# A change to a kernel

A Trainium2 kernel in Tile. Each change is traced through the code before it is run; then its result is given, and at the end why.

## The inputs

From the reference program:

~~~python
D_MODEL = 1024
BATCH = 1
SEQ = 1024
DEPTH = 2
SB_HEADS = 8
SB_HEAD_DIM = 64
SB_WIDTH = SB_HEADS * SB_HEAD_DIM
RET_HEADS = 4
RET_HEAD_DIM = 128
RET_WIDTH = RET_HEADS * RET_HEAD_DIM
EVEN_IN = 3 * SB_WIDTH + 4 * RET_WIDTH
GLA_HEADS = 4
GLA_DK = 128
GLA_DV = 256
GLA_K_WIDTH = GLA_HEADS * GLA_DK
GLA_V_WIDTH = GLA_HEADS * GLA_DV
GLA_GATE_RANK = 16
GLA_GATE_TAU = 16.0
ODD_IN = 2 * GLA_K_WIDTH + 2 * GLA_V_WIDTH + GLA_GATE_RANK
D_FF = 2816
CONV_WIDTH = 3
Q_BLOCK = 128
RET_CHUNK = 128
GLA_CHUNK = 64
ROPE_BASE = 10000.0
EPS = 1e-6
N_EVEN = (DEPTH + 1) // 2
N_ODD = DEPTH // 2
kernel_name = "hybrid_stickbreak_retention_gla_convffn"
_drawn_inputs = setup_inputs
def setup_inputs(seed: int = 0) -> dict:
    key = jax.random.key(seed)
    ks = jax.random.split(key, 20)
    f32 = jnp.float32
    def nrm(k, shape, scale):
        return jax.random.normal(k, shape, f32) * scale
    return {
        'x': nrm(ks[0], (BATCH, SEQ, D_MODEL), 1.0),
        'mix_norm_g': 1.0 + nrm(ks[1], (DEPTH, D_MODEL), 0.02),
        'even_w_in': nrm(ks[2], (N_EVEN, D_MODEL, EVEN_IN), D_MODEL ** -0.5),
        'sb_q_gain': 1.0 + nrm(ks[3], (N_EVEN, SB_HEAD_DIM), 0.02),
        'sb_k_gain': 1.0 + nrm(ks[4], (N_EVEN, SB_HEAD_DIM), 0.02),
        'ret_out_gain': 1.0 + nrm(ks[5], (N_EVEN, RET_HEAD_DIM), 0.02),
        'even_w_out': nrm(ks[6], (N_EVEN, SB_WIDTH + RET_WIDTH, D_MODEL), (SB_WIDTH + RET_WIDTH) ** -0.5),
        'odd_w_in': nrm(ks[7], (N_ODD, D_MODEL, ODD_IN), D_MODEL ** -0.5),
        'gla_w_alpha': nrm(ks[8], (N_ODD, GLA_GATE_RANK, GLA_K_WIDTH), GLA_GATE_RANK ** -0.5),
        'gla_b_alpha': nrm(ks[9], (N_ODD, GLA_K_WIDTH), 0.1),
        'gla_out_gain': 1.0 + nrm(ks[10], (N_ODD, GLA_DV), 0.02),
        'odd_w_out': nrm(ks[11], (N_ODD, GLA_V_WIDTH, D_MODEL), GLA_V_WIDTH ** -0.5),
        'ffn_norm_g': 1.0 + nrm(ks[12], (DEPTH, D_MODEL), 0.02),
        'ffn_w_up': nrm(ks[13], (DEPTH, D_MODEL, 2 * D_FF), D_MODEL ** -0.5),
        'ffn_conv_w': nrm(ks[14], (DEPTH, CONV_WIDTH, D_FF), CONV_WIDTH ** -0.5),
        'ffn_conv_b': nrm(ks[15], (DEPTH, D_FF), 0.01),
        'ffn_w_down': nrm(ks[16], (DEPTH, D_FF, D_MODEL), D_FF ** -0.5),
    }
def setup_inputs(seed=0):
    import zlib
    import numpy as np
    out = dict(_drawn_inputs(seed))
    spreads = {}
    factors = {'sb_q_gain': 8.0,
     'sb_k_gain': 8.0,
     'ret_out_gain': 4.598,
     'gla_b_alpha': 2.909,
     'gla_out_gain': 6.198,
     'ffn_norm_g': 2.784,
     'ffn_conv_b': 7.837}
    for name, (base, spread) in spreads.items():
        noise = np.random.default_rng([zlib.crc32(name.encode()), seed]).standard_normal(out[name].shape)
        drawn = base * np.exp(spread * noise) if base else spread * noise
        out[name] = __import__('jax').numpy.asarray(drawn.astype(out[name].dtype))
    for name, factor in factors.items():
        out[name] = (out[name] * factor).astype(out[name].dtype)
    return out
~~~

## The kernel

This version passes the check below. Parts that the changes do not touch are left out, as marked.

~~~python
import collections
import contextlib
import functools
import itertools
import numpy as np
import concourse.bass as bass
import concourse.tile as tile
from concourse import mybir
F32 = mybir.dt.float32
F32R = mybir.dt.float32r
BF16 = mybir.dt.bfloat16
AF = mybir.ActivationFunctionType
ALU = mybir.AluOpType
PSUM = bass.MemoryType.PSUM
P = 128
T = 1024
D = 1024
NC = 8
NF = 22
EPS = 1e-6
HALVES = (slice(0, 512), slice(512, 1024))
class Trunk:
# ... lines 23 to 27 left out
    def op(self, p):
        return [self.big[p >= 12].tile([P, 512], F32R, tag=f"s{p}{t}", name="op", bufs=1) for t in "hl"]
    def pj(self, name, tag="pj"):
        return self.psum.tile([P, 512], F32, tag=tag, name=name, bufs=2)
    def stat(self, name, tag="st"):
        return self.psum.tile([P, 512], F32, tag=tag, name=name, bufs=1)
# ... lines 34 to 47 left out
        hi = self.wp.tile([P, 512], F32R, tag="wh", name="wh", bufs=6)[:, :n]
        self.last_hi = nc.scalar.copy(hi, x).ins
        lo = self.wp.tile([P, 512], F32R, tag="wl", name="wl", bufs=6)[:, :n]
# ... lines 51 to 54 left out
    def unit(self, ps, ops, half, c, last=NC - 1):
# ... lines 56 to 58 left out
        hi, lo = ops[c // per]
# ... lines 60 to 63 left out
    def begin(self, gen):
        if gen is not None:
            wait = next(gen, None)
            if wait is not None:
# ... lines 68 to 83 left out
        for (srcs, body), after in zip(units, [u[0] for u in units[1:]] + [then]):
# ... lines 85 to 116 left out
        hi, lo = ws[c // 2]
# ... lines 118 to 145 left out
        nc.vector.tensor_tensor(lo, x, hi.bitcast(F32), op=ALU.subtract)
        ps = self.stat(name)
        nc.tensor.matmul(ps, self.ones_r, hi, start=True, stop=False)
        nc.tensor.matmul(ps, self.ones_r, lo, start=False, stop=True)
# ... lines 150 to 152 left out
        nc.scalar.activation(out, mean, AF.Ln, scale=k, bias=self.eps)
# ... lines 154 to 156 left out
        nc.vector.scalar_tensor_tensor(out if res is None else res, tmp, 1.5, out, op0=ALU.add, op1=ALU.mult)
    def norm_begin(self, pool, bufs=1, tags=("ssum0", "ssum1", "nsq")):
# ... lines 159 to 164 left out
        add = (nc.gpsimd if add_on_pool else nc.vector).tensor_tensor
# ... lines 166 to 183 left out
        hi, lo = [self.xs.tile([P, T], F32R, tag="xs", name=n, bufs=16) for n in ("xhi", "xlo")]
# ... lines 185 to 189 left out
    def norm_end(self, tok, second="O", parts=None):
        nc = self.nc
        self.rstd = self.cp.tile([P, T], F32, tag="rstd", name="rstd", bufs=1)
# ... lines 193 to 215 left out
    def out_left(self, wsrc, d, get, engine, early, third=False):
# ... lines 217 to 224 left out
        def add(o, a, b, op=ALU.subtract):
            nc.gpsimd.tensor_tensor(raw[o], raw[a], raw[b], op=op)
        def sums():
            load("21")
            load("22")
            raw["s2"] = get("s2")
            add("21", "11", "21")
            add("s2", "22", "21")
        load("11")
        if early:
            sums()
# ... lines 236 to 242 left out
        if not early:
            sums()
        if third:
# ... lines 246 to 253 left out
        if not third:
            add("12", "12", "s2")
            yield operand("12")
    def out_lefts(self, wsrc, ds, n, engine=None, early=False, third=False):
        def get(i):
            def f(k):
                if i == 0 and k != "s2" and engine is None and not early:
# ... lines 261 to 264 left out
        ops = [self.out_left(wsrc, d, get(i), engine, early, third) for i, d in enumerate(ds)]
        made = [[], []]
        for _ in range(n):
            for i in range(2):
                made[i].append(next(ops[i]))
        return [itertools.chain(m, o) for m, o in zip(made, ops)]
    def out_sum(self, cat, k, c, engine):
        i, j = c, c + 4
        t1, t2 = HALVES
        x, y, w, z = cat[i][:, t1], cat[i][:, t2], cat[j][:, t1], cat[j][:, t2]
# ... lines 275 to 278 left out
        engine.tensor_tensor(o, a, b, op=ALU.subtract)
    def out_hi(self, cat, k, c):
        i, j = c, c + 4
        b = cat[i if k in (1, 5, 7) else j][:, HALVES[k in (3, 5, 6)]]
        if k not in self.right[c]:
            self.right[c][k] = self.op(self.slot[c, k])
        return self.nc.scalar.copy(self.right[c][k][0], b).ins
    def out_lo(self, cat, k, c, engine):
        i, j = c, c + 4
        b = cat[i if k in (1, 5, 7) else j][:, HALVES[k in (3, 5, 6)]]
        hi, lo = self.right[c][k]
        return engine.tensor_tensor(lo, b, hi.bitcast(F32), op=ALU.subtract).ins
    def out_split(self, cat, k, c, engine):
        return self.out_hi(cat, k, c), self.out_lo(cat, k, c, engine)
# ... lines 293 to 298 left out
    def out_first(self, cat, res, norm, mm, gate):
        nc, tc = self.nc, self.tc
        self.xs.release()
        self.big = [None, tc.alloc_tile_pool(name="big1", bufs=1, side="right", reuse_waits="tile")]
        self.right = [{} for _ in range(4)]
        self.slot = {(c, k): o + c for k, o in ((7, 0), (5, 4), (4, 8), (1, 12), (2, 16), (3, 20), (6, 24))
                     for c in range(4)}
        for k in (1, 2, 3, 6):
            for c in range(4):
                self.right[c][k] = self.op(self.slot[c, k])
# ... lines 309 to 318 stand in the diff
            for _ in mm:
                pass
            for c in range(4):
                H(1, c)
            next(norm)
            for c in range(4):
                L(1, c, g)
            for c in range(3):
# ... lines 327 to 358 stand in the diff
        banks = {}
        begin = {}
        def product(bank, k):
            lefts = [next(o) for o in ops]
# ... lines 363 to 372 stand in the diff
            else:
                order = [(p, c, m) for some in ((cs[:3], cs[3:]) if k == 2 else (cs,))
                         for m in range(3) for c in some for p in range(2)]
            for p, c, m in order:
                left, right = lefts[p][m == 2], self.right[c][k][m == 1]
                nc.tensor.matmul(banks[bank, p], left[:, c * P:(c + 1) * P], right,
                                 start=(start and c == cs[0] and m == 0), stop=(c == cs[-1] and m == 2),
                                 skip_group_check=True)
        def sums(block, bank, end):
            for p, d in enumerate(ds):
                d, s = d + (4 if block[0] == "2" else 0), HALVES[block[1] == "2"]
                if (block, p) not in begin:
                    begin[block, p] = h[d][:, s] if not part else \
                        self.rr.tile([P, 512], F32, tag="rr", name="rr", bufs=8)
                    nc.sync.dma_start(begin[block, p], res[d][:, s])
                x = begin[block, p]
                i = nc.vector.tensor_tensor(h[d][:, s] if end else x, banks[bank, p], x, op=ALU.add)
                self.last_sum = i.ins
        product("x", 1)
        yield
        if third:
# ... lines 394 to 408 stand in the diff
            product("x", 5)
            sums("22", "x", True)
            sums("12", "x", True)
            product("z", 4)
            sums("21", "z", True)
            return
        sums("11", "x", False)
        yield
        product("y", 2)
        if not part:
            sums("11", "y", True)
        product("x", 6)
        sums("21", "x", False)
        yield
        product("z", 7)
        sums("22", "z", False)
        if part:
            sums("11", "y", True)
        yield
        product("x", 5)
        sums("22", "x", True)
        product("z", 4)
        sums("21", "z", True)
        product("x", 3)
        sums("12", "x", True)
    def sb_qk(self, pool, begin=None):
        nc = self.nc
        q, k = [[self.lp.tile([P, T], F32R, tag="L", name="qk", bufs=10) for _ in range(n)] for n in (2, 3)]
        rows = slice(0, 64), slice(64, 128)
        es = [None] * 4
        def split(st, s, ts, key):
            gain = self.cols[:, key:key + 1]
            for hd in range(2):
                own = rows[hd]
                nc.scalar.activation(ts[hd][own, s], st[own], AF.Copy, scale=gain[own])
            for hd in range(2):
                own, other = rows[hd], rows[1 - hd]
                t = ts[hd][own, s]
                low = ts[2][own, s] if key else ts[hd][other, s]
                nc.vector.scalar_tensor_tensor(low, st[own], gain[own], t.bitcast(F32), op0=ALU.mult, op1=ALU.subtract)
            if key:
                for hd in range(2):
                    nc.gpsimd.tensor_copy(ts[hd][rows[1 - hd], s], ts[hd][rows[hd], s])
        def evac(tp, ps):
            if begin and tp > 1:
                e = [begin() for _ in range(2)]
            else:
                e = [pool.tile([P, 512], F32, tag=t, name=t, bufs=2) for t in ("e0", "e1")]
            es[tp] = e[0]
            rt = self.rstd_tok[:, 2 * tp:2 * tp + 2]
            for j in range(2):
                js = slice(j * 256, (j + 1) * 256)
                nc.scalar.activation(e[1][:, js], ps[:, js], AF.Square, scale=rt[:, j:j + 1])
# ... lines 462 to 481 left out
            s = HALVES[tp // 2]
            yield 2
            for i, ts in enumerate((q, k)):
                st = self.stat("st")
                for j in range(4):
                    o = j % 2 * 256 + i * P
                    nc.tensor.transpose(st[:, j * P:(j + 1) * P], es[tp - 1 + j // 2][:, o:o + P], self.ident)
                split(st, s, ts, i)
                yield 3
        return q, k, evac
    def sb_attend(self, q, k, v, vc, cat, pool):
# ... lines 493 to 508 left out
        def weights(z, hd, b, e, end):
            n = e - b
            r = pool.tile([P, 513], F32, tag="r", name="r", bufs=3)
            rest = r[:, :n]
# ... lines 513 to 515 left out
            if e == end:
                first = 1.0
            else:
                first = r[:, n:n + 1]
# ... lines 520 to 528 left out
            tp = self.psum.tile([P, 512], F32, tag="T", name="T", bufs=2)
# ... lines 530 to 538 left out
                ob[0] = self.psum.tile([P, 512], F32, tag="O", name="O", bufs=1)
# ... lines 540 to 571 left out
        rot = self.lp.tile([P, T], F32, tag="L", name="rot", bufs=10)
        def evac(half, ps):
            s = HALVES[half]
            t = pool.tile([P, 512], F32, tag="e0", name="e0", bufs=2)
# ... lines 576 to 581 left out
    def ret_attend(self, h, q, k, v, vc, cat, pool, com):
# ... lines 583 to 586 left out
        kz = self.lp.tile([P, T], F32, tag="L", name="kz", bufs=10)
        for s in HALVES:
            tp = self.psum.tile([P, 512], F32, tag="T", name="kzT", bufs=2)
# ... lines 590 to 592 left out
            nc.scalar.activation(kz[:, s], tp, AF.Copy, scale=zeta)
            yield 1
        state = None
        for half, s in enumerate(HALVES):
            sc = self.psum.tile([P, 512], F32, tag="T", name="sc", bufs=2)
# ... lines 598 to 600 left out
            st = pool.tile([P, 512], F32, tag="st", name="st", bufs=2)
            nc.vector.scalar_tensor_tensor(
                st.rearrange("p (a b) -> p a b", b=P), sc.rearrange("p (a b) -> p a b", b=P), dcol,
                self.causal.unsqueeze(1).broadcast_to([P, 4, P]), op0=ALU.mult, op1=ALU.mult)
            yield 1
            ob = self.psum.tile([P, 512], F32, tag="O", name="ro", bufs=1)
            for j in range(4):
                n = half * 4 + j
# ... lines 609 to 611 left out
                nc.tensor.matmul(ob[:, js], vn, st[:, js], start=True, stop=(n == 0))
# ... lines 613 to 624 left out
            if half == 1:
                self.flush()
            if h == 3 and half == 1:
                sq, o = ob, com.tile([P, 512], F32, tag="e1", name="e1", bufs=2)
                nc.scalar.activation(o, ob, AF.Copy, scale=self.cols[:, 2:3])
                nc.scalar.activation(sq, ob, AF.Square)
            else:
                sq, o = [pool.tile([P, 512], F32, tag=t, name=t, bufs=1) for t in ("e3", "e5")]
                nc.scalar.activation(sq, ob, AF.Square)
                nc.scalar.activation(o, ob, AF.Copy, scale=self.cols[:, 2:3])
            def norm(s=s, sq=sq, o=o, last=(h == 3 and half == 1)):
                hi = com.tile([P, 512], F32R, tag="e0", name="e4h", bufs=2) if last else \
                    pool.tile([P, 512], F32R, tag="e4", name="e4h", bufs=1)
                lo = pool.tile([P, 512], F32R, tag="e2", name="e6", bufs=1)
                nc.scalar.copy(hi, sq)
                nc.vector.tensor_tensor(lo, sq, hi.bitcast(F32), op=ALU.subtract)
                yield 2
                ps = self.stat("rs", "O" if last else "st")
# ... lines 643 to 653 left out
                nc.scalar.activation(e, e, AF.Exp, scale=-0.5)
# ... lines 655 to 664 left out
            if h == 3 and half == 1:
# ... lines 666 to 668 left out
    def gate_products(self):
        ps = [self.pj("pj") for _ in range(2)]
        ops, parts = self.ahead
        for _ in parts:
            pass
        def mms():
            for c in (0, *range(NC - 1, 0, -1)):
                for half in range(2):
                    self.unit(ps[half], ops, half, c, last=1)
                    self.tick()
                yield True
        return ps, mms()
# ... lines 681 to 696 stand in the diff
        self.zeros = pool.tile([P, 1], F32, name="zeros")
        self.ident_bf = pool.tile([P, P], BF16, name="ident_bf")
        self.mneg = pool.tile([P, P], BF16, name="mneg")
        neg = self.wp.tile([P, 512], F32, tag="wr", name="neg", bufs=6)[:, :P]
        nc.sync.dma_start(neg, a["con"][:, 2 * P:])
        nc.vector.tensor_copy(self.ident_bf, self.ident)
        nc.vector.tensor_copy(self.mneg, neg)
        nc.vector.memset(self.zeros, 0.0)
        self.zeros = self.zeros.broadcast_to([P, 512])
    def even_mixer(self, pss, res):
        nc, tc, a = self.nc, self.tc, self.a
        self.pending, self.ahead, self.split_engine = [], None, None
        cat = [self.ap.tile([P, T], F32, tag="ac", name="cat", bufs=8) for _ in range(NC)]
        def values(com, u, tags=()):
            v = com.tile([P, NC, 256], F32, tag="v", name="v", bufs=2)
            def evac(tp, ps):
                for tb in (2 * tp, 2 * tp + 1):
                    nc.scalar.activation(v[:, tb, :], ps[:, tb % 2 * 256:(tb % 2 + 1) * 256], AF.Copy,
                                         scale=self.rstd_tok[:, tb:tb + 1])
            return v, self.project_tok([a["we_v"][u, 0], a["we_v"][u, 1]], evac, tags)
        with tc.tile_pool(name="lp", bufs=1, reuse_waits="tile") as self.lp, \
                tc.tile_pool(name="com", bufs=1, reuse_waits="tile") as com:
            self.mixer_constants(com)
            with tc.tile_pool(name="sb", bufs=1, reuse_waits="tile") as pool:
# ... lines 721 to 731 left out
                def raw_gate(h):
                    def evac(half, ps):
                        c = cat[4 + h][:, HALVES[half]]
                        nc.vector.tensor_tensor(c, ps, self.rstd[:, HALVES[half]], op=ALU.mult)
                        t = com.tile([P, 512], F32, tag="e1", name="sg", bufs=2)
                        self.gate_sig = nc.scalar.activation(t, c, AF.Sigmoid).ins
# ... lines 738 to 745 left out
                for _ in self.work([work], [a["we_t"][8]]):
                    pass
# ... lines 748 to 752 left out
                nc.gpsimd.tensor_tensor(self.cos, self.cos, self.rstd, op=ALU.mult)
                nc.gpsimd.tensor_tensor(self.sin, self.sin, self.rstd, op=ALU.mult)
                for p in range(4):
# ... lines 756 to 770 left out
                    with tc.manual_schedule(engines=self.MANUAL):
                        self.weave(attend, (work, (80, 48, 80, 64)[p]), 72 * P + 24 * self.PAUSE)
                        for _ in work:
                            pass
                v = v[2]
            with tc.tile_pool(name="ret", bufs=1, reuse_waits="tile") as pool:
# ... lines 777 to 800 left out
                group = self.gate(cat, res, com, ps, mm)
# ... lines 802 to 814 left out
        hi, lo = self.right[c][k] = self.op(self.slot[c, k])
        nc.scalar.activation(hi, x, AF.Copy, scale=g)
        nc.vector.scalar_tensor_tensor(lo, x, g, hi.bitcast(F32), op0=ALU.mult, op1=ALU.subtract)
    def gla_split(self, k, c, x, engine):
        nc = self.nc
        hi, lo = self.right[c][k] = self.op(self.slot[c, k])
        i = nc.scalar.copy(hi, x)
        engine.tensor_tensor(lo, x, hi.bitcast(F32), op=ALU.subtract)
        return i.ins
    def gla_mixed(self, c, h):
        t1, t2 = HALVES
        def split(k, x):
            hi, lo = self.right[c][k] = self.op(self.slot[c, k])
            i = self.nc.scalar.copy(hi, x).ins
            self.nc.vector.tensor_tensor(lo, x, hi.bitcast(F32), op=ALU.subtract)
            if k == 6:
                self.t2_hi = i
# ... lines 832 to 840 left out
    def project_pair(self, u, v, fin, pool, s2, ahead=False):
# ... lines 842 to 845 left out
        banks = {}
        def product(bank, k):
            hi, lo = next(ops)
            start = bank not in banks
            if start:
                banks[bank] = self.psum.tile([P, 512], F32, tag="T" if bank == "z" else "pj", name="pp", bufs=2)
            ps = banks[bank]
            for c in range(4):
                bh, bl = self.right[c][k]
                w = slice(c * P, (c + 1) * P)
                nc.tensor.matmul(ps, hi[:, w], bh, start=(start and c == 0), stop=False, skip_group_check=True)
                nc.tensor.matmul(ps, hi[:, w], bl, start=False, stop=False, skip_group_check=True)
                nc.tensor.matmul(ps, lo[:, w], bh, start=False, stop=(c == 3), skip_group_check=True)
            return ps
        def add(x, y, o=None):
# ... lines 861 to 892 left out
    def gla_values(self, s, ops, vt, tags=("pj", "z", "T")):
        nc = self.nc
        banks = {}
        def product(bank, k):
            hi, lo = next(ops)
            start = bank not in banks
            if start:
                tag = tags["xyz".index(bank)]
                banks[bank] = [self.psum.tile([P, 512], F32, tag=tag, name="pv", bufs=2) for _ in range(2)]
            for i in range(4):
                ps = banks[bank][i // 2][:, (i % 2) * 256:(i % 2 + 1) * 256]
                t = slice(i * P, (i + 1) * P)
                for j in range(2):
                    bh, bl = self.right[2 * s + j][k]
                    w = slice(j * 256, (j + 1) * 256)
                    nc.tensor.matmul(ps, bh[:, t], hi[:, w], start=(start and j == 0 and i % 2 == 0), stop=False,
                                     skip_group_check=True)
                    nc.tensor.matmul(ps, bl[:, t], hi[:, w], start=False, stop=False, skip_group_check=True)
                    nc.tensor.matmul(ps, bh[:, t], lo[:, w], start=False, stop=(j == 1), skip_group_check=True)
        def out(bank, t, cols, first=False):
# ... lines 913 to 965 left out
        nc.scalar.activation(ek, ek, AF.Exp, scale=1.0 / 16)
# ... lines 967 to 976 left out
        for _ in self.project_pair(self.a["wod_t"][h], self.a["wod_t"][4 + h], fin, pool, s2):
# ... lines 978 to 995 left out
    def gla_attend(self, h, q, k, v, fac, pool):
# ... lines 997 to 999 left out
        cat = [self.ap.tile([P, T], F32, tag="ac", name="go", bufs=8) for _ in range(2)]
# ... lines 1001 to 1007 left out
        for half, s in enumerate(HALVES):
            sc = self.psum.tile([P, 512], F32, tag="T", name="gsc", bufs=2)
# ... lines 1010 to 1012 left out
            st = pool.tile([P, 512], F32, tag="st", name="gst", bufs=2)
# ... lines 1014 to 1028 left out
                    cb = self.psum.tile([P, 512], F32, tag="O", name="gcb", bufs=1)[:, :256]
# ... lines 1030 to 1039 left out
            sq = self.psum.tile([P, 512], F32, tag="T", name="sq", bufs=2)
# ... lines 1041 to 1054 left out
    def odd_mixer(self, start, dec, outs, res):
# ... lines 1056 to 1092 left out
        for _ in itertools.chain(*mixed[:2]):
            pass
        for _ in itertools.islice(works[0], 2):
            pass
        for _ in itertools.chain(*mixed[2:]):
            pass
        for _ in works[0]:
            pass
        t2_hi = self.t2_hi
        for i, (x, half) in enumerate(self.late):
            with self.tc.issue_after(t2_hi) if i > 1 else contextlib.nullcontext():
                self.square_sum(x, halves=(half,))
# ... lines 1105 to 1116 left out
        nc.scalar.copy(self.walpha, raw)
        nc.gpsimd.tensor_tensor(self.walpha[64:], raw[64:], self.walpha[64:].bitcast(F32), op=ALU.subtract)
# ... lines 1119 to 1123 left out
        nc.vector.tensor_tensor(self.rstd2, self.rstd, self.rstd, op=ALU.mult)
# ... lines 1125 to 1131 left out
        def step(n):
            for _ in itertools.islice(work, n):
                pass
# ... lines 1135 to 1146 left out
        for h in range(4):
# ... lines 1148 to 1152 left out
            if h == 2:
                v.append(self.vp.tile([P, NC, 512], F32, tag="v", name="gv", bufs=1))
                for s in range(2):
                    for _ in self.gla_values(s, self.value_operands(1, s), v[1]):
                        pass
            o = self.gla_attend(h, *e[h], v[h // 2], fac[h], p2)
            gates = self.gla_gates(h, o, p1, s2(), None if h < 3 else later)
            if h < 3:
                for _ in gates:
                    pass
# ... lines 1163 to 1166 left out
        self.lg = pool("lg", "right")
        self.rr = pool("rr", "right")
        cat = []
# ... lines 1170 to 1174 left out
        free = [self.slot[c, k] for k in self.ORDER for c in range(4)]
        old, self.slot = self.right, dict(zip(
# ... lines 1177 to 1179 left out
        new = [{} for _ in range(4)]
        hi, lo = functools.partial(self.out_hi, cat), functools.partial(self.out_lo, cat)
        def split(k, c):
            hi(k, c)
            lo(k, c, nc.gpsimd)
        def product():
            self.right = old
            next(gates)
            self.right = new
        def end():
            x, t = later.pop(0)
# ... lines 1191 to 1199 stand in the diff
        def pull(i):
            while True:
                yield made[i].popleft() if made[i] else next(lefts[i])
        def left():
# ... lines 1204 to 1261 stand in the diff
        p1.release()
        return
    def sums_psum(self, x, g, banks, split):
        nc = self.nc
# ... lines 1266 to 1273 stand in the diff
        yield split(7, b)
        v(b, x[3], gb, a, op0=ALU.mult, op1=ALU.subtract)
        v(a, x[2], gb, a, op0=ALU.mult, op1=ALU.subtract)
        split(5, b)
        yield split(4, a)
    def ffn_direct(self, c, k, h, gi):
        nc = self.nc
        d, s = {1: (c, HALVES[0]), 2: (c + 4, HALVES[0]), 3: (c + 4, HALVES[1])}[k]
        g = self.gains[:, gi * NC + d:gi * NC + d + 1]
        hi, lo = self.right[c][k] = self.op(self.slot[c, k])
        nc.scalar.activation(hi, h[d][:, s], AF.Copy, scale=g)
        nc.vector.scalar_tensor_tensor(lo, h[d][:, s], g, hi.bitcast(F32), op0=ALU.mult, op1=ALU.subtract)
    def ffn_mixed(self, cs, h, gi, banks):
        nc = self.nc
        t1, t2 = HALVES
        def split(c, k, x):
            hi, lo = self.right[c][k] = self.op(self.slot[c, k])
            i = nc.scalar.copy(hi, x)
            j = nc.vector.tensor_tensor(lo, x, hi.bitcast(F32), op=ALU.subtract)
            return i.ins, j.ins
        sums = []
        for c in cs:
            d = gi * NC + c
            g = self.gains[:, d:d + 1], self.gneg[:, 4 * gi - 4 + c:4 * gi - 3 + c], self.gains[:, d + 4:d + 5]
            x = h[c][:, t1], h[c][:, t2], h[c + 4][:, t1], h[c + 4][:, t2]
            sums.append(self.sums_psum(x, g, banks(c), functools.partial(split, c)))
        for _ in range(3):
            last = [next(x) for x in sums][-1]
        return last
# ... lines 1303 to 1313 left out
    def up_operands(self, raw, s2):
# ... lines 1315 to 1318 left out
        g(a21, a11, a21, op=ALU.subtract)
        g(s2, a22, a21, op=ALU.subtract)
# ... lines 1321 to 1325 left out
        g(a12, a12, s2, op=ALU.subtract)
        yield self.operand(a12)
    def put(self, j, k, x):
        nc = self.nc
        t = self.ap.tile([P, T], F32R, tag="ac", name="put", bufs=8)
        hi, lo = t[:, :512], t[:, 512:]
        nc.scalar.copy(hi, x)
        nc.vector.tensor_tensor(lo, x, hi.bitcast(F32), op=ALU.subtract)
        nc.sync.dma_start(self.bsp[j // 2][k], t.bitcast(F32))
    def ffn_up(self, layer, j, pools, first=None, mid=None, squares=None, stats=None):
        nc = self.nc
        cw = self.conv[:, j * 4:j * 4 + 4]
        t1, t2 = HALVES
# ... lines 1339 to 1341 left out
        if first is None:
            s2 = pool.tile([P, 512], F32, tag="s2", name="s2", bufs=1)
            ops = self.up_operands(self.up_weights(layer, j), s2)
        else:
            ops = first
        banks = {}
        lefts = {}
        def product(bank, k, cs=range(4)):
            if k not in lefts:
                lefts[k] = next(ops)
            hi, lo = lefts[k]
            start = bank not in banks
            if start:
                banks[bank] = self.pj("up", ("z", "T")[self.nup % 2])
                self.nup += 1
            ps = banks[bank]
            for c in cs:
                bh, bl = self.right[c][k]
                w = slice(c * P, (c + 1) * P)
                nc.tensor.matmul(ps, hi[:, w], bh, start=(start and c == 0), stop=False, skip_group_check=True)
                nc.tensor.matmul(ps, hi[:, w], bl, start=False, stop=False, skip_group_check=True)
                nc.tensor.matmul(ps, lo[:, w], bh, start=False, stop=(c == 3), skip_group_check=True)
            return ps
# ... lines 1365 to 1368 left out
        if first is not None:
# ... lines 1370 to 1382 left out
        def gate(s, x):
            o = s.start
            us = u[:, 2 + o:514 + o]
            if first is not None and o:
                nc.scalar.copy(us, x)
                x = us
            ev(us, x, self.rstd[:, s], ALU.mult)
            c = self.pj("uc")
            nc.scalar.activation(c, u[:, o:o + 512], AF.Identity, scale=cw[:, 0:1], bias=cw[:, 3:4])
            nc.vector.scalar_tensor_tensor(c, u[:, o + 1:o + 513], cw[:, 1:2], c, op0=ALU.mult, op1=ALU.add)
            nc.vector.scalar_tensor_tensor(c, u[:, o + 2:o + 514], cw[:, 2:3], c, op0=ALU.mult, op1=ALU.add)
            self.silu(c)
            g = pools[1].tile([P, 512], F32, tag="g", name="g", bufs=2)
            ev(g, c, self.rstd[:, s], ALU.mult)
            return g
# ... lines 1398 to 1439 left out
    def load_a(self, g, k, m):
# ... lines 1441 to 1448 left out
        self.nc.sync.dma_start(t, src[:, HALVES[k in ("21", "22")]])
# ... lines 1450 to 1454 left out
        hi, lo = self.dops[g, m, str(k)] = self.op(self.dslot[m, k])
        self.nc.sync.dma_start(hi.bitcast(F32), t[:, :512])
        self.nc.sync.dma_start(lo.bitcast(F32), t[:, 512:])
    def mix_a(self, g, k, m):
        tt = self.nc.gpsimd.tensor_tensor
        a11, a21, a22 = [self.da[g, m, i] for i in ("11", "21", "22")]
        if k == 1:
            tt(a21, a11, a21, op=ALU.subtract)
        else:
            s2 = self.da[g, m, "s2"] = self.da.get((g, m, "s2")) or self.stage_a(g, m, "s2")
            tt(s2, a22, a21, op=ALU.subtract)
    def prep_a(self, g, k, m):
# ... lines 1467 to 1472 left out
        elif k == 3:
            tt(a12, a12, s2, op=ALU.subtract)
# ... lines 1475 to 1479 left out
    def ffn_down(self, h, after, before_last):
        nc = self.nc
        steps = [(g, k) for g in range(len(self.GROUPS)) for k in self.ORDER]
        sets = [("z", "z", "T", "T"), ("pj", "pj", "O", "st")]
        banks = {}
        t1, t2 = HALVES
        target = {1: (0, t1), 2: (0, t1), 6: (4, t1), 7: (4, t2), 5: (4, t2), 4: (4, t1), 3: (0, t2)}
        def multiply(g, k, m, n):
            start, end = m == 0 and k in (1, 2, 7), m == self.GROUPS[g] - 1
            bank = {1: "x", 6: "x", 5: "x", 3: "x", 2: "y", 7: "z", 4: "z"}[k]
            if start:
                tag = sets[(g + (k == 1)) % 2][n]
                banks[bank, n] = self.psum.tile([P, 512], F32, tag=tag, name="dn",
                                                bufs=2 if tag in ("z", "T", "pj") else 1)
            ps = banks[bank, n]
# ... lines 1495 to 1520 left out
    def layer(self, cat, group, wout, res, gi, layer, after, final, bsp, hsp):
# ... lines 1522 to 1528 left out
        if not final:
            self.big[0] = pool("big0", "right")
            for k in (7, 5, 4):
                for c in range(4):
                    self.right[c][k] = self.op(self.slot[c, k])
            h += [self.ap.tile([P, T], F32, tag="ac", name="h", bufs=8) for d in range(NC)]
            lefts, made = list(self.lefts), [collections.deque(), collections.deque()]
            def pull(i):
                while True:
                    yield made[i].popleft() if made[i] else next(lefts[i])
            def make():
                for i in range(2):
# ... lines 1541 to 1576 stand in the diff
                    pass
        begin = self.last_sum
        for _ in self.out_group((2, 3), self.out_lefts(wout, (2, 3), 0, nc.vector), h, res, False):
            pass
        self.rr.release()
        free = [self.slot[c, k] for k in self.ORDER for c in range(4)]
        self.slot = dict(zip([(c, k) for c in range(2) for k in (1, 2, 3, 6, 7, 5, 4)] +
                             [(c, k) for k in (1, 3, 2, 6, 7, 5, 4) for c in (2, 3)], free))
        self.right = [{} for _ in range(4)]
        wk = [pool("wk0"), pool("wk1")]
        s2 = wk[0].tile([P, 512], F32, tag="s2", name="s2", bufs=1)
        ops = self.up_operands(self.up_weights(layer, 0), s2)
        ops = itertools.chain([next(ops) for _ in range(4)], ops)
        self.norm_begin(self.lg, 3, ("glo", "glo", "glo"))
        self.ntmp = [wk[1].tile([P, 512], F32, tag="g", name="nsq", bufs=2) for _ in HALVES] + \
            [self.lg.tile([P, 512], F32, tag="glo", name="nsq", bufs=3)]
        def banks(c):
            if c < 3:
                return self.stat("mx", "O"), self.stat("mx", "st")
            return self.pj("mx"), self.pj("mx")
        for c in range(2):
            with tc.issue_after(begin):
# ... lines 1599 to 1602 left out
                self.ffn_mixed((c,), h, gi, banks)
# ... lines 1604 to 1606 left out
        def squares():
            for i in range(2):
                ps = self.pj("sq")
                nc.scalar.activation(ps, h[2][:, HALVES[i]], AF.Square)
# ... lines 1611 to 1614 left out
        memory = [(wk[1], "b11"), (wk[1], "t1"), (wk[1], "d"), (wk[0], "p")]
# ... lines 1616 to 1618 left out
        first = [ops, lambda: self.ffn_mixed((2, 3), h, gi, banks), squares,
                 lambda: self.norm_end(False, "pj", parts)]
# ... lines 1621 to 1625 left out
        for j in range(NF):
            self.ffn_up(layer, j, wk, *(first if j == 0 else ()))
# ... lines 1628 to 1635 left out
        self.dslot = self.slot
        left = [pool("sa0"), pool("sa1")]
        names = [f"{n}{m}" for m in range(3) for n in ("a21", "a22", "s2")]
        tags = [(self.slot[3, k] >= 12, f"s{self.slot[3, k]}{t}") for k in self.ORDER for t in "hl"]
# ... lines 1640 to 1667 left out
        def before_last():
            if not final:
                with tc.issue_after(self.last_hi):
                    nc.scalar.preload_act_table_set("natural_log_exp_and_others")
                free = [self.slot[c, k] for c in (2, 3) for k in self.ORDER] + \
# ... lines 1673 to 1697 left out
    def run(self):
        nc, tc, a = self.nc, self.tc, self.a
        with tc.tile_pool(name="cp", bufs=1) as self.cp, \
# ... lines 1701 to 1703 left out
            self.psum = tc.alloc_tile_pool(name="psm", bufs=1, space=PSUM)
            self.xs = tc.alloc_tile_pool(name="xs", bufs=1, side="right", reuse_waits="tile")
# ... lines 1706 to 1714 left out
            ps = self.psum.tile([P, 512], F32, tag="T", name="warm", bufs=2)
# ... lines 1716 to 1759 left out
            res = [a["xT"][c] for c in range(NC)]
            cat, group = self.even_mixer(pss, res)
# ... lines 1762 to 1848 left out
~~~

## The check

Each version is built for the chip and then run in the instruction-level simulator with its race detector on. The run must end, and the outputs must be finite and agree with the reference within bounds. A version can fail by a data race, a semaphore race, a deadlock, NaN or inf, wrong values, a read of memory that it has not written, or a refusal by the build. The simulator fills memory that was never written with NaN and refuses most reads of bytes that still belong to an earlier tile. Tile gives a tile its slot at its first write; tiles of one tag take their slots in the order in which the code first writes them, while other ready work may be reordered; a deadlock over slots is found when the kernel is built.

## Change 1, to the kernel above

~~~diff
--- before.py
+++ after.py
@@ -309,10 +309,10 @@
         v, g = nc.vector, nc.gpsimd
         sp = functools.partial(self.out_split, cat)
         self.h = []
-        group = self.out_group((0, 1), self.lefts, self.h, res, True, third="wz")
+        group = self.out_group((0, 1), self.lefts, self.h, res, True, third=True)
         H = functools.partial(self.out_hi, cat)
         L = functools.partial(self.out_lo, cat)
-        self.sums = [None] * 4
+        self.sums, self.last = [None] * 4, [None] * 2
         with tc.manual_schedule(engines=self.MANUAL):
             next(norm)
             next(norm)
@@ -327,32 +327,57 @@
                 H(2, c)
             for _ in norm:
                 pass
+            for c in range(3):
+                H(3, c)
             self.sums[0] = self.out_sums(cat, 0, [self.stat("mx", "O"), self.stat("mx", "st")])
-            next(self.sums[0])
             gate(0, 0)
-            self.last_silu = gate(1, 0)
+            gate(1, 0)
             for c in range(3):
                 L(2, c, g)
             next(group)
-            next(self.sums[0])
-            gate(0, 1)
-            H(2, 3)
-            L(2, 3, v)
-            gate(1, 1)
+            first, _, low, _ = self.sums[0]
+            first(6)
+            low(6)
+            for half, k in ((0, 2), (1, 3)):
+                x = gate(half, 1)
+                hi, _ = self.right[3][k]
+                nc.scalar.copy(hi, x)
+                if half == 0:
+                    for c in range(3):
+                        L(3, c, g)
+                self.last[half] = x
+            for half, k in ((0, 2), (1, 3)):
+                hi, lo = self.right[3][k]
+                v.tensor_tensor(lo, self.last[half], hi.bitcast(F32), op=ALU.subtract)
+                nc.scalar.copy(cat[7][:, HALVES[half]], self.last[half])
             next(group)
         return group
     def out_sums(self, cat, c, banks):
         t1, t2 = HALVES
         x, y = cat[c], cat[c + 4]
-        def split(k, x):
-            if k not in self.right[c]:
-                self.right[c][k] = self.op(self.slot[c, k])
-            hi, lo = self.right[c][k]
-            self.nc.scalar.copy(hi, x)
-            self.nc.vector.tensor_tensor(lo, x, hi.bitcast(F32), op=ALU.subtract)
-        self.nc.scalar.activation(banks[0], x[:, t2], AF.Copy, scale=-1.0)
-        yield
-        yield from self.sums_psum((x[:, t1], x[:, t2], y[:, t1], y[:, t2]), (1.0, None, 1.0), banks, split)
+        b11, b12, b21, b22 = x[:, t1], x[:, t2], y[:, t1], y[:, t2]
+        a, b = banks
+        v, copy = self.nc.vector, self.nc.scalar.copy
+        bank = {6: a, 7: b, 5: b, 4: a}
+        copy(a, b12)
+        def low(*ks):
+            for k in ks:
+                hi, lo = self.right[c][k]
+                v.tensor_tensor(lo, bank[k], hi.bitcast(F32), op=ALU.subtract)
+        def high(*ks):
+            for k in ks:
+                if k not in self.right[c]:
+                    self.right[c][k] = self.op(self.slot[c, k])
+                copy(self.right[c][k][0], bank[k])
+        def first(*ks):
+            v.tensor_tensor(b, b22, a, op=ALU.subtract)
+            v.tensor_tensor(a, b11, b, op=ALU.add)
+            high(*(ks or (6, 7)))
+        def second():
+            v.tensor_tensor(b, b22, a, op=ALU.subtract)
+            v.tensor_tensor(a, b21, a, op=ALU.subtract)
+            high(5, 4)
+        return first, second, low, high
     def out_group(self, ds, ops, h, res, part, cs=range(4), third=False):
         nc = self.nc
         t1, t2 = HALVES
@@ -363,10 +388,10 @@
             start = (bank, 0) not in banks
             if start:
                 for p in range(2):
-                    if third and bank in third:
+                    if third and bank == "z":
                         banks[bank, p] = self.stat("out", ("O", "st")[p])
                     else:
-                        banks[bank, p] = self.pj("out", {"x": "z", "y": "T", "z": "T" if third else "pj"}[bank])
+                        banks[bank, p] = self.pj("out", {"x": "z", "y": "T", "z": "pj", "w": "pj"}[bank])
             if not third or k not in (1, 2, 3):
                 order = [(p, c, m) for c in cs for p in range(2) for m in range(3)] if third and k == 6 else \
                     [(p, c, m) for p in range(2) for c in cs for m in range(3)]
@@ -394,15 +419,17 @@
             product("y", 2)
             yield
             product("w", 3)
+            yield
             sums("11", "x", False)
             yield
             sums("11", "y", True)
             yield
+            sums("12", "w", False)
+            yield
             product("x", 6)
             yield
-            sums("12", "w", False)
+            product("z", 7)
             yield
-            product("z", 7)
             sums("21", "x", False)
             sums("22", "z", False)
             yield
@@ -681,16 +708,15 @@
     def gate(self, cat, res, pool, ps, mm):
         nc, norm = self.nc, self.last_norm
         self.lefts = self.out_lefts(self.a["wo_e"], (0, 1), 2, third=True)
-        u = [None, None]
         def evac(half, step):
             s = HALVES[half]
+            x = ps[half]
             if step == 0:
-                t = pool.tile([P, 512], F32, tag="e0", name="e0", bufs=2)
-                nc.vector.tensor_tensor(t, ps[half], self.rstd[:, s], op=ALU.mult)
-                u[half] = t
-                return nc.scalar.activation(t, t, AF.Silu).ins
+                nc.vector.tensor_tensor(x, x, self.rstd[:, s], op=ALU.mult)
+                nc.scalar.activation(x, x, AF.Silu)
             else:
-                return nc.vector.tensor_tensor(cat[7][:, s], cat[7][:, s], u[half], op=ALU.mult).ins
+                nc.vector.tensor_tensor(x, x, cat[7][:, s], op=ALU.mult)
+            return x
         return self.out_first(cat, res, norm, mm, evac)
     def mixer_constants(self, pool):
         nc, a = self.nc, self.a
@@ -1191,9 +1217,6 @@
             nc.vector.tensor_tensor(x, x, t, op=ALU.mult)
         def chain(c, banks=None):
             return self.out_sums(cat, c, banks or [self.stat("mx", "O"), self.stat("mx", "st")])
-        def rest(x):
-            for _ in x:
-                pass
         product()
         lefts = self.out_lefts(a["wo_o"], (0, 1), 0, third=True)
         made = [collections.deque(), collections.deque()]
@@ -1204,58 +1227,65 @@
             for i in range(2):
                 made[i].append(next(lefts[i]))
         self.h = []
-        group = self.out_group((0, 1), [pull(i) for i in range(2)], self.h, res, True, (0, 1, 3, 2), "w")
+        group = self.out_group((0, 1), [pull(i) for i in range(2)], self.h, res, True, (0, 1, 3, 2), True)
         with tc.manual_schedule(engines={mybir.EngineType.DVE, mybir.EngineType.Activation}):
             product()
             product()
             c0 = chain(0)
-            next(c0)
             product()
             for c in range(4):
                 hi(1, c)
-            next(c0)
+            c0[0]()
             for c in range(4):
                 lo(1, c, nc.gpsimd)
             left()
             product()
-            next(c0)
+            c0[2](6)
             product()
+            c0[2](7)
+            c0[1]()
             end()
             split(2, 0)
             split(2, 1)
             product()
             end()
             left()
-            rest(c0)
+            c0[2](5, 4)
             end()
             split(2, 3)
             end()
             split(2, 2)
             next(group)
             c1 = chain(1)
-            next(c1)
-            next(c1)
-            for c in (0, 1, 3, 2):
-                split(3, c)
+            c1[0]()
+            split(3, 0)
+            split(3, 1)
+            c1[2](6, 7)
+            c1[1]()
             left()
-            next(c1)
+            c1[2](5, 4)
+            split(3, 3)
+            split(3, 2)
             next(group)
-            rest(c1)
-            c3, c2 = chain(3), chain(2, [self.pj("mx") for _ in range(2)])
-            for x in (c3, c2):
-                next(x)
-                next(x)
-            next(c3)
-            rest(c3)
+            c3 = chain(3)
+            c3[0]()
             self.h += [self.ap.tile([P, T], F32, tag="ac", name="h", bufs=8) for d in range(NC)]
             next(group)
+            c3[2](6, 7)
+            next(group)
+            next(group)
+            c2 = chain(2, [self.pj("mx", "T") for _ in range(2)])
+            c2[0]()
             left()
+            c3[1]()
+            c2[2](6)
             next(group)
-            next(c2)
             next(group)
-            rest(c2)
+            c3[2](5, 4)
+            c2[2](7)
+            c2[1]()
             left()
-            next(group)
+            c2[2](5, 4)
             next(group)
             for _ in group:
                 pass
@@ -1266,8 +1296,7 @@
         v = nc.vector.scalar_tensor_tensor
         a, b = banks
         ga, gn, gb = g
-        if gn is not None:
-            nc.scalar.activation(a, x[1], AF.Copy, scale=gn)
+        nc.scalar.activation(a, x[1], AF.Copy, scale=gn)
         v(b, x[3], gb, a, op0=ALU.mult, op1=ALU.add)
         v(a, x[0], ga, b, op0=ALU.mult, op1=ALU.add)
         yield split(6, a)
@@ -1541,36 +1570,39 @@
                     made[i].append(next(lefts[i]))
             self.lefts[:] = [pull(i) for i in range(2)]
             s = self.sums
+            _, second, low, high = s[0]
             with tc.manual_schedule(engines={mybir.EngineType.DVE, mybir.EngineType.Activation}):
-                for c in range(3):
-                    self.out_hi(cat, 3, c)
-                    self.out_lo(cat, 3, c, nc.gpsimd)
+                high(7)
                 make()
-                self.out_hi(cat, 3, 3)
-                self.out_lo(cat, 3, 3, nc.vector)
-                for _ in s[0]:
-                    pass
-                s[1] = self.out_sums(cat, 1, [self.pj("mx") for _ in range(2)])
-                next(s[1])
+                low(7)
+                second()
+                low(5, 4)
                 next(group)
-                next(s[1])
-                make()
-                for _ in s[1]:
-                    pass
+                s[1] = self.out_sums(cat, 1, [self.stat("mx", "O"), self.stat("mx", "st")])
+                s[1][0]()
+                next(group)
+                s[1][2](6)
                 next(group)
                 s[2] = self.out_sums(cat, 2, [self.pj("mx", "T") for _ in range(2)])
+                s[2][0]()
+                make()
+                s[1][2](7)
+                s[2][2](6)
+                next(group)
                 s[3] = self.out_sums(cat, 3, [self.pj("mx") for _ in range(2)])
-                for c in (2, 3):
-                    next(s[c])
-                    next(s[c])
+                s[3][0]()
+                s[2][2](7)
+                s[3][2](6)
                 next(group)
+                s[1][1]()
+                s[3][2](7)
                 make()
+                s[1][2](5, 4)
                 next(group)
-                for c in (2, 3):
-                    next(s[c])
-                for c in (2, 3):
-                    for _ in s[c]:
-                        pass
+                s[2][1]()
+                s[3][1]()
+                s[2][2](5, 4)
+                s[3][2](5, 4)
                 next(group)
                 nc.scalar.preload_act_table_set("natural_log_exp_and_others")
                 for _ in group:
~~~

### Trace

1. Hunks in order.
- `out_first`: `third=True`; k=3 highs moved in from `layer`; gate results stay in `ps[half]`; `self.last` holds them; `self.last_silu` is gone.
- `out_sums`: now four closures (first, second, low, high) over banks a and b, with `copy(a, b12)` run at the call.
- `out_group`: bank "z" goes to tags O/st, "w" to pj; yields are added and `sums("12","w")` moves before product 6.
- `gate`: multiply and Silu run in place in the pj banks.
- `odd_mixer`: chain calls and `next(group)` are reordered; c2 uses tag T.
- `sums_psum`: the `None` branch is removed.
- `layer`: new interleaving; s[1] on O/st, s[2] on T, s[3] on pj.

2. Arithmetic of `out_sums`. Old: a = -b12, b = b22 + a, a = b11 + b. New: a = b12, `b = b22 - a`, `a = b11 + b`. Values for 6 and 7 agree. `second` gives b = b22 - a and a = b21 - a, matching the old x[3]-a and x[2]-a written to 5 and 4. The map `{6: a, 7: b, 5: b, 4: a}` fits. `second` destroys 6 and 7, so every `low(6)`, `low(7)` must precede it (steps 6, 7). The remaining printed `sums_psum` caller, `ffn_mixed`, passes a `gneg` slice, so dropping the `None` branch loses nothing.

3. Operand legality. `v.tensor_tensor(b, b22, a)` has one PSUM input, as do `a = b11 + b`, `low` (bank against SBUF hi), the gate multiply by rstd and the one by cat[7]. The Trainium skill's PSUM page allows VectorE at most one PSUM tensor input; no added line has two. PSUM writes are F32, 4 bytes. GpSimd gets only `L(2,c,g)` and `L(3,c,g)` on cat, SBUF.

4. Gate by hand. `gate(0,0)`, `gate(1,0)` leave silu(ps*rstd) in the two pj banks. `gate(0,1)` multiplies by cat[7] t1 and ScalarE copies into right[3][2] hi. Key 2 reads cat[j] at HALVES[0], key 3 at HALVES[1], so the pairs (0,2), (1,3) are right. right[3][2] and right[3][3] exist from the `for k in (1, 2, 3, 6)` loop. `lo` reads `self.last` while it is still in PSUM, then `nc.scalar.copy(cat[7]...)` stores the product for the c=3 sums. `self.last[half]` is set before use. `L(3,c,g)` needs highs of c=0..2: `H(3, c)` precedes it. c=3 is not redone in `layer`, and both its halves are written here.

5. Could the longer life of the two pj banks block? The next printed pj claim is "w" in product 3, in `layer`. The last reads of the gate banks are the cat[7] copies, earlier in both the code and the ScalarE order. Product 1 uses tag z, product 2 tag T, the c=0 sums O/st. No cycle.

6. `layer` trips. Group stops: 1 = x1, 2 = y2, 3 = w3, 4 = sum 11x, 5 = sum 11y, 6 = sum 12w, 7 = x6, 8 = z7, 9 = sums 21x/22z. `out_first` takes 1 and 2.
- `first(6)` and `low(6)` were done; `high(7)`, `low(7)`, `second()`, `low(5,4)` finish c=0; then stop 3. right[0][7] is made by the `(7, 5, 4)` loop.
- s[1] takes O/st after c=0's last read. Stop 5 frees y's T banks, then s[2] takes T. Stop 6 frees w's pj banks, then s[3] takes pj.
- Before stop 7, lows of 6 exist for c=0,1,2,3. Before stop 8, lows of 7 exist for all four: c=1 before `s[1][1]()`, c=2 before stop 7, c=3 just after it.
- z7 claims O/st after `s[1][2](5, 4)`, the last reader. s[2] and s[3] run `second` after their low(7). 5 and 4 are complete before stop 9, and products 5 and 4 follow in the final loop.

7. `odd_mixer` trips.
- c0: first, low 6, low 7, second, low 5/4, in that order. c1: first, low 6/7, second, low 5/4. Its O/st claims come after c0's last read.
- Stop 1 follows all k=2 splits (and k=1), stop 2 follows c1; c3 first then takes O/st; stop 3 needs all k=3 splits, done before stop 2.
- c3 low 6/7; stops 4 and 5 release T; c2 takes T. c3 second, c2 low 6, stops 6 and 7: all lows of 6 exist. c3 low 5/4, c2 low 7, c2 second, c2 low 5/4, stop 8. z7 has every 7 and O/st are free.

8. Does `high(6, 7)` for c0 write a slot too early? Hi of (0,7) is now traced before later gate products that read `old`. If its slot were still read by one of them, ScalarE could wait on itself under the manual schedule. Counting `product()` calls: one outside the block, then two, then one before `c0[0]()`, four in all; if each finishes one key, 16 slots are free, and only four k=1 operands plus (0,6) and (0,7) are needed by then. The map and `ORDER` are in left-out lines, so this stays a residual risk rather than a finding.

9. Tag "ac" has 8 buffers, all cat, when h is first written. Stop 5 writes h[0] and h[1] and needs two free slots. In `layer`, cat[0] and cat[4] are finished, and cat[1] is too, since s[1]'s `second` reads only `b22` and `b21`. In `odd_mixer`, cat 0, 4, 1, 5 are finished, and cat[3] after `c3[0]()`. Two are available on both paths. h[4], h[5] are first written by end sums after all chain reads. `self.h` is extended before stop 5.

10. Accumulation order. "12" now takes w before x6; bank w is separate, so the value is unchanged. `sums("22","z",False)` reads z=M7 before product 4 adds to it; x holds M1+M6 at `sums("21","x")`. The tag rr has 8 buffers for four blocks times two p, so earlier use of "12" fits. With third false, "z" still maps to pj.

11. Left operands: `layer` makes three ahead, for keys 3, 6 and 7; 5 and 4 come through `next(lefts[i])`. `odd_mixer` keeps five `left()` calls. At most two unused per p are queued, four wh tiles of 6; product 1's have been consumed. No growth.

12. Removed names: `rest` has no printed caller left, nor has `u`. `self.last_silu` has no printed reader; left-out lines cannot be judged. The removed `.ins` returns were used only for that.

13. Weighing. No printed line gives a fault. The riskiest new access is z7's claim of O/st behind live sums; it is closed by `s[1][2](5, 4)` in `layer` and `c3[2](5, 4)` in `odd_mixer`, each ahead of stop 8. Residual risks are the unseen slot map in step 8 (a deadlock) and a hidden reader of `last_silu`. The forecast is a pass.

Verdict before the run: it passes the check (chance of passing: 84 in 100).

### Result

The version passed the check. It also gave the right result on a Trainium2 chip.

## Why change 1 passed

A near version read memory that it had not written, or went out of bounds:

~~~text
RuntimeError: Attempt to read data for sbuf tensor op_5657 (id: 768) accessed memory that's potentially conflicting with
  - xlo_196 (line 184, 
~~~

From that version to this one:

~~~diff
--- before.py
+++ after.py
@@ -425,7 +425,7 @@
             sums("11", "y", True)
             yield
+            sums("12", "w", False)
+            yield
             product("x", 6)
-            yield
-            sums("12", "w", False)
             yield
             product("z", 7)
@@ -1281,7 +1281,7 @@
             c2[2](6)
             next(group)
+            next(group)
             c3[2](5, 4)
             c2[2](7)
-            next(group)
             c2[1]()
             left()
@@ -1590,10 +1590,11 @@
                 s[2][2](6)
                 next(group)
-                next(group)
                 s[3] = self.out_sums(cat, 3, [self.pj("mx") for _ in range(2)])
                 s[3][0]()
                 s[2][2](7)
+                s[3][2](6)
+                next(group)
                 s[1][1]()
-                s[3][2](6, 7)
+                s[3][2](7)
                 make()
                 s[1][2](5, 4)
~~~

The easiest place to break is `product("x", 6)` in `layer`. It reads hi and lo of key 6 for all four c, and c=3's are written only by `s[3][0]()` and `s[3][2](6)`. `out_first` created that tile in the loop `for k in (1, 2, 3, 6)`, so the lookup succeeds even before any write.

In this version `sums("12", "w", False)` forms stop 6 and the product stop 7. In `layer`, stop 6 comes before `s[3]` is built, and stop 7 follows `s[3][2](6)`.

In the near version the product was stop 6 and the w sum stop 7, with both `next(group)` calls ahead of `s[3] = self.out_sums(...)`. The product therefore read `right[3][6]` before its first write in code order. `big1` is allocated after `self.xs.release()`, so an unwritten `op` tile can overlie old `xs` bytes. The message names an `op` read conflicting with `xlo_196`, and that fits. That `op_5657` is c=3's key 6 tile is likely, since the message gives neither c nor k.

The rule is the stated check: a slot is taken at first write, and most reads of bytes that still belong to an earlier tile are refused. `s[3]` cannot simply move earlier: it uses two "pj" banks, which w holds until stop 6. Hence the sum moved ahead of the product.

The trace in hindsight. The forecast was right. Step 6 decided it with "Before stop 7, lows of 6 exist for c=0,1,2,3" and "Stop 6 frees w's pj banks, then s[3] takes pj"; the near version breaks the first of these.

Step 3 is false in "GpSimd gets only": the moved `split(3, 0)` to `split(3, 2)` calls also run `lo(k, c, nc.gpsimd)`. They read cat in SBUF, so its conclusion stands.

Step 13 ranked z7's claim of O/st as the riskiest access. The near run shows that the x6 read was at least as exposed.

The result settles, for this kernel, step 8's doubt about the left-out slot map and `ORDER`, and step 12's about a hidden reader of `last_silu`. Both rested on left-out lines.

To carry over. When the stops of a generator that issues products are reordered, number its stops again and check at each caller that every operand the next product reads was written earlier in the code, above all where the operand tile was created in advance.
